# A change to a kernel

A Trainium2 kernel in Tile. Each change is traced through the code before it is run; then its result is given, and at the end why.

## The inputs

From the reference program:

~~~python
D_MODEL = 1024
BATCH = 1
SEQ = 512
DEPTH = 1
HEAD_DIM = 64
MIX_WIDTH = D_MODEL
NSA_WIDTH = MIX_WIDTH // 2
DSA_WIDTH = MIX_WIDTH - NSA_WIDTH
NSA_HEADS = NSA_WIDTH // HEAD_DIM
NSA_KV_HEADS = 2
NSA_KV_W = NSA_KV_HEADS * HEAD_DIM
DSA_HEADS = DSA_WIDTH // HEAD_DIM
DSA_KV_HEADS = 2
DSA_KV_W = DSA_KV_HEADS * HEAD_DIM
IDX_HEADS = 4
IDX_DIM = 64
CMP_BLOCK = 32
CMP_STRIDE = 16
CMP_HIDDEN = 256
SEL_BLOCK = 64
SEL_TOPN = 16
WINDOW = 512
DSA_TOPK_MAX = 256
ROPE_THETA = 10000.0
EPS = 1e-6
Q_BLOCK = 128
SEL_Q_BLOCK = 64
NEG = -1e30
FORCE = 1e6
ATTN_SCALE = HEAD_DIM ** -0.5
IN_WIDTHS = (NSA_WIDTH, NSA_KV_W, NSA_KV_W, NSA_KV_W, NSA_KV_W, NSA_KV_W, NSA_KV_W,
             3 * NSA_HEADS, NSA_WIDTH,
             DSA_WIDTH, DSA_KV_W, DSA_KV_W, IDX_HEADS * IDX_DIM, IDX_DIM, IDX_HEADS, DSA_WIDTH)
IN_COLS = sum(IN_WIDTHS)
kernel_name = "hymba_nsa_dsa_hybrid_layer"
_drawn_inputs = setup_inputs
def setup_inputs(seed: int = 0) -> dict:
    key = jax.random.key(seed)
    k = jax.random.split(key, 18)
    L = DEPTH
    Dh = HEAD_DIM
    def nrm(kk, shape, scale):
        return jax.random.normal(kk, shape, jnp.float32) * scale
    def gain(kk, n):
        return 1.0 + 0.01 * jax.random.normal(kk, (L, n), jnp.float32)
    return {
        "x": nrm(k[0], (BATCH, SEQ, D_MODEL), 1.0),
        "norm_gain": gain(k[1], D_MODEL),
        "w_in": nrm(k[2], (L, D_MODEL, IN_COLS), D_MODEL ** -0.5),
        "nsa_q_gain": gain(k[3], Dh),
        "nsa_kc_gain": gain(k[4], Dh),
        "nsa_ks_gain": gain(k[5], Dh),
        "nsa_kw_gain": gain(k[6], Dh),
        "cmp_pe_k": nrm(k[7], (L, CMP_BLOCK, Dh), 0.1),
        "cmp_k_w1": nrm(k[8], (L, CMP_BLOCK * Dh, CMP_HIDDEN), (CMP_BLOCK * Dh) ** -0.5),
        "cmp_k_b1": nrm(k[9], (L, CMP_HIDDEN), 0.01),
        "cmp_k_w2": nrm(k[10], (L, CMP_HIDDEN, Dh), CMP_HIDDEN ** -0.5),
        "cmp_pe_v": nrm(k[11], (L, CMP_BLOCK, Dh), 0.1),
        "cmp_v_w1": nrm(k[12], (L, CMP_BLOCK * Dh, CMP_HIDDEN), (CMP_BLOCK * Dh) ** -0.5),
        "cmp_v_b1": nrm(k[13], (L, CMP_HIDDEN), 0.01),
        "cmp_v_w2": nrm(k[14], (L, CMP_HIDDEN, Dh), CMP_HIDDEN ** -0.5),
        "dsa_q_gain": gain(k[15], Dh),
        "dsa_k_gain": gain(k[16], Dh),
        "w_out": nrm(k[17], (L, MIX_WIDTH, D_MODEL), MIX_WIDTH ** -0.5),
    }
def setup_inputs(seed=0):
    import zlib
    import numpy as np
    out = dict(_drawn_inputs(seed))
    spreads = {}
    factors = {'norm_gain': 8.0,
     'nsa_q_gain': 8.0,
     'nsa_kc_gain': 32.863,
     'nsa_ks_gain': 8.0,
     'nsa_kw_gain': 8.0,
     'cmp_pe_k': 8.0,
     'cmp_k_b1': 30.566,
     'cmp_pe_v': 12.589,
     'cmp_v_b1': 64.0,
     'dsa_q_gain': 8.0,
     'dsa_k_gain': 8.0}
    for name, (base, spread) in spreads.items():
        noise = np.random.default_rng([zlib.crc32(name.encode()), seed]).standard_normal(out[name].shape)
        drawn = base * np.exp(spread * noise) if base else spread * noise
        out[name] = __import__('jax').numpy.asarray(drawn.astype(out[name].dtype))
    for name, factor in factors.items():
        out[name] = (out[name] * factor).astype(out[name].dtype)
    return out
~~~

## The kernel

This version passes the check below. Parts that the changes do not touch are left out, as marked.

~~~python
import itertools
from collections import defaultdict
from contextlib import ExitStack
import concourse.bass as bass
import concourse.tile as tile
from concourse import mybir
from concourse._compat import with_exitstack
F32 = mybir.dt.float32
F32R = mybir.dt.float32r
BF16 = mybir.dt.bfloat16
I32 = mybir.dt.int32
AF = mybir.ActivationFunctionType
ALU = mybir.AluOpType
S, D, HD = 512, 1024, 64
NT = S // 128
KB = D // 128
NEG = -1e30
EPS = 1e-6
SCALE = HD ** -0.5
TOPK = 128
CMP_BLOCK, CMP_STRIDE = 32, 16
NCMP = (S - CMP_BLOCK) // CMP_STRIDE + 1
CHUNKS = [
# ... lines 24 to 37 left out
WCOLS = {}
WOFF = {}
# ... lines 40 to 44 left out
WTOT = _o
WMAX = max(n for name, n in WCOLS.items() if name != "I")
C_ID = 0
C_COS = 128
C_SIN = C_COS + NT * HD
C_TRI = C_SIN + NT * HD
C_CMASK = C_TRI + 128
C_VALID = C_CMASK + NT * 32
C_CCOS = C_VALID + 2
C_CSIN = C_CCOS + HD
C_TOT = C_CSIN + HD
ARENA = 2824
ARENA_R = 5376
WARM = 9
RTB = 4
COST = 1 / 2400
TBUFS, AHEAD, LAG = 3, 3, 2
WDVE, WMOD = 3, 5
R0, X0, L0 = 1.0, 0.5, 2.0
W1MOD = 5
RA, X1, X2, X3, X4 = 0.2, 0.32, 0.4, 0.5, 0.2
PAUSE, LEAD, RAWB, W1B = 2.0, 8.0, 4, 8
MAGIC = float(0x5F3759DF)
LATENCY = {
# ... lines 69 to 71 left out
    ("Pool", "PE"): 145, ("Pool", "DVE"): 75, ("Pool", "Activation"): 80, ("Pool", "Pool"): 97,
    ("SP", "PE"): 900, ("SP", "DVE"): 950, ("SP", "Activation"): 900, ("SP", "Pool"): 950,
}
URGENT, SOON = 3000, 300
PE_URGENT, PE_SOON = 200, 60
ROUNDS = 3
PORT = 10
AGAIN = 45, 112, 0
def set_order(tc):
    insts = [i for i in tc.nc.cur_bb.bb.instructions if hasattr(i, "outs") and len(list(i.outs))]
    count = len(insts)
    eng = [str(i.engine).split(".")[-1] for i in insts]
    before = [set() for _ in insts]
    def aps(i):
        return [(w, ap) for w, l in ((False, i.ins), (True, i.outs)) for ap in l if hasattr(ap, "bass_ap")]
    def free(ap):
        n = 1
        for _, d in list(ap.ap)[1:]:
            n *= d
        return n
    def cost(i, e):
# ... lines 93 to 98 left out
        if e == "PE":
            wide = len(ins) > 1 and str(ins[0].dtype).endswith("float32") and not i.is_transpose
            slow = 2 if "warm" in acc[0][1].bass_ap.tensor.name or "warm" in acc[-1][1].bass_ap.tensor.name else 1
            return max(108, slow * n * (4 if wide else 1) * 0.425 + 12), 0
# ... lines 103 to 110 left out
    def reads_bank(i, e):
        if e != "Activation":
            return None
        return any(bass.MemoryType.PSUM in str(getattr(ap.bass_ap.tensor, "space", "")) for w, ap in aps(i) if not w)
    def shared(i, e):
        reads = [ap for w, ap in aps(i) if not w and free(ap) > 1]
        bank = any(bass.MemoryType.PSUM in str(getattr(ap.bass_ap.tensor, "space", "")) for ap in reads)
        reads = [ap for ap in reads if bass.MemoryType.PSUM not in str(getattr(ap.bass_ap.tensor, "space", ""))]
        if e == "Pool":
            return "Memset" not in type(i).__name__
        name = type(i).__name__
        if e != "DVE" or any(x in name for x in ("Max", "MatchReplace", "Reciprocal", "Custom", "Memset")):
            return False
        return len(reads) > 1 or len(reads) == 1 and not bank and any(x in name for x in ("TensorCopy", "TensorScalarPtr"))
# ... lines 125 to 150 left out
    for bufs, names in ring.values():
# ... lines 152 to 162 left out
    after = [[] for _ in insts]
# ... lines 164 to 172 left out
    sums = [len(list(i.outs)) > 1 for i in insts]
    def gap(j, k):
        return 0 if eng[j] == eng[k] == "PE" else LATENCY.get((eng[j], eng[k]), 120)
# ... lines 176 to 232 left out
    for e in ("PE", "DVE", "Activation", "Pool", "SP"):
        for j, k in zip(order[e], order[e][1:]):
            tc.add_manual_dep(insts[k], insts[j].name, mybir.DependencyInfo(
                mybir.DependencyClass.NoSync, mybir.DependencyReason.DATA), reason="set_order")
@with_exitstack
def tile_hybrid_layer(ctx, tc, xT, x, ng, win, gains, peT, w1, b1, w2, wout, cst, out):
    nc = tc.nc
    PSUM = bass.MemoryType.PSUM
    const = ctx.enter_context(tc.tile_pool(name="const", bufs=1))
    wp = ctx.enter_context(tc.tile_pool(name="wp", bufs=2))
    b8 = ctx.enter_context(tc.tile_pool(name="b8", bufs=1))
    work = ctx.enter_context(tc.tile_pool(name="work", bufs=2))
    psum = ctx.enter_context(tc.tile_pool(name="psum", bufs=2, space=PSUM))
    BANKS = {"mm": 2, "S": 2, "T": 2, "O": 2}
    def ps(tag, name):
        return psum.tile([128, 512], F32, tag=tag, name=name, bufs=BANKS[tag])
    arenas = {}
    for dt, n, nm in ((F32, ARENA, "arena"), (F32R, ARENA_R, "arena_r")):
        arenas[dt] = [const.tile([128, n], dt, tag=nm, name=nm), 0]
    def carve(shape, dt):
        n = 1
        for d in shape:
            n *= d
        w = n // 2 if dt == BF16 else n
        a = arenas[F32R if dt == F32R else F32]
        v = a[0][:, a[1]:a[1] + w]
        a[1] += w
        if dt == BF16:
            v = v.bitcast(dt)
        if len(shape) == 1:
            return v
        names = "abcde"[:len(shape)]
        return v.rearrange("p (" + " ".join(names) + ") -> p " + " ".join(names), **dict(zip(names[:-1], shape[:-1])))
# ... lines 266 to 268 left out
    for part in ("hi", "lo"):
        hT[part] = const.tile([128, KB, S], F32R, tag="hT" + part, name="hT" + part)
    def load_raw(src, shape, name, where=None):
        tag, bufs = where or ("raw", RAWB)
        v = wp.tile(shape, F32, tag=tag, name=name, bufs=bufs)
        nc.sync.dma_start(v, src)
        return v
    lo_turn = [0]
    def split(raw, hi, lo, engine=None):
        nc.scalar.copy(hi, raw)
        if engine is None:
            lo_turn[0] += 1
            engine = nc.vector if lo_turn[0] % WMOD == 0 else nc.gpsimd
        engine.tensor_tensor(lo, raw, hi.bitcast(F32), op=ALU.subtract)
    W = {}
    def queue_chunk(name):
        n = WCOLS[name]
        hi = wp.tile([128, KB, WMAX], F32R, tag="whi", name="whi_" + name)
        lo = wp.tile([128, KB, WMAX], F32R, tag="wlo", name="wlo_" + name)
        src = win[:, WOFF[name]:WOFF[name] + KB * n].rearrange("p (k c) -> p k c", k=KB)
        for i in range(4):
            sl = slice(2 * i, 2 * i + 2)
            raw = load_raw(src[:, sl, :], [128, 2, n], f"raw_{name}{i}")
            split(raw, hi[:, sl, :n], lo[:, sl, :n])
        W[name] = (hi[:, :, :n], lo[:, :, :n])
    def proj(out_ps, w, t):
        hi, lo = w
        tsl = slice(t * 128, (t + 1) * 128)
        for k in range(KB):
            for a, b in ((hT["hi"], hi), (hT["hi"], lo), (hT["lo"], hi)):
                nc.tensor.matmul(out_ps, a[:, k, tsl], b[:, k, :],
                                 start=(k == 0 and b is hi and a is hT["hi"]),
                                 stop=(k == KB - 1 and a is hT["lo"]))
            yield 3 * COST * out_ps.shape[-1]
    def projT(out_ps, w, c0):
        hi, lo = w
        csl = slice(c0, c0 + 128)
        for k in range(KB):
            for a, b in ((hT["hi"], hi), (hT["lo"], hi), (hT["hi"], lo)):
                nc.tensor.matmul(out_ps, b[:, k, csl], a[:, k, :],
                                 start=(k == 0 and b is hi and a is hT["hi"]),
                                 stop=(k == KB - 1 and b is lo))
            yield 3 * COST * S
    def rsqrt(y, a, n, p=128, tag="nw", magic=MAGIC):
        yi = work.tile([128, 16], I32, tag=tag + "i", name=tag + "i", bufs=2)[:p, :n]
        t = work.tile([128, 16], F32, tag=tag + "t", name=tag + "t", bufs=2)[:p, :n]
        ah = work.tile([128, 16], F32, tag=tag + "a", name=tag + "a", bufs=2)[:p, :n]
        nc.vector.tensor_scalar(yi, a.bitcast(I32), 1, None, op0=ALU.logical_shift_right)
        nc.vector.tensor_scalar(yi, yi, -1.0, magic, op0=ALU.mult, op1=ALU.add)
        nc.vector.tensor_scalar(ah, a, -0.5, None, op0=ALU.mult)
        cur = yi.bitcast(F32)
        for _ in range(3):
            nc.vector.tensor_tensor(t, cur, cur, op=ALU.mult)
            nc.vector.tensor_tensor(t, t, ah, op=ALU.mult)
            nc.vector.scalar_tensor_tensor(y, t, 1.5, cur, op0=ALU.add, op1=ALU.mult)
            cur = y
    tri = carve([S + 384], BF16)
    nc.vector.memset(tri, 0.0)
    warm = ps("O", "warm")
    for _ in range(WARM):
        nc.tensor.matmul(warm, tri[:, :128], tri[:, :S], start=True, stop=True)
    ones = carve([1], F32)
    nc.vector.memset(ones, 1.0)
    nc.scalar.activation(ones, ones, AF.Square)
    nI = WCOLS["I"]
    hi = wp.tile([128, KB, 352], F32R, tag="whiI", name="whi_I", bufs=1)[:, :, :nI]
    lo = wp.tile([128, KB, 352], F32R, tag="wloI", name="wlo_I", bufs=1)[:, :, :nI]
    src = win[:, WOFF["I"]:WOFF["I"] + KB * nI].rearrange("p (k c) -> p k c", k=KB)
    Ips = [ps("mm" if t < 2 else "S", f"I_{t}") for t in range(NT)]
    NI = [92 if t == 0 else nI for t in range(NT)]
    for k0, k1 in ((0, 1), (1, 2), (2, 4), (4, 6), (6, 8)):
        sl = slice(k0, k1)
        xraw = load_raw(xT[:, sl, :], [128, k1 - k0, S], f"xT{k0}", where=("four", 4))
        raw = load_raw(src[:, sl, :], [128, k1 - k0, nI], f"raw_I{k0}", where=("raw", RAWB))
        for k in range(k0, k1):
            r = xraw[:, k - k0, :]
            nc.scalar.activation(hT["hi"][:, k, :], r, AF.Copy, scale=ngt[:, k:k + 1])
            nc.vector.scalar_tensor_tensor(hT["lo"][:, k, :], r, ngt[:, k:k + 1],
                                           hT["hi"][:, k, :].bitcast(F32), op0=ALU.mult, op1=ALU.subtract)
            split(raw[:, k - k0, :], hi[:, k, :], lo[:, k, :], nc.vector)
            for a, b in ((hT["hi"], hi), (hT["lo"], hi), (hT["hi"], lo)):
                for t in range(NT):
                    nc.tensor.matmul(Ips[t][:, :NI[t]], a[:, k, t * 128:(t + 1) * 128], b[:, k, :NI[t]],
                                     start=(k == 0 and b is hi and a is hT["hi"]), stop=(k == KB - 1 and b is lo))
    vx = carve([NT], F32)
    rstd = carve([NT], F32)
    epsv = carve([NT], F32)
    epsh = carve([NT], F32)
    rrow = carve([S], F32)
    def x_stats():
        for t in range(NT):
            xn = load_raw(x[t * 128:(t + 1) * 128, :], [128, D], f"xn{t}", where=("four", 4))
            nc.scalar.activation(xn, xn, AF.Square, accum_out=vx[:, t:t + 1])
        nc.vector.tensor_scalar(vx, vx, 1.0 / D, EPS, op0=ALU.mult, op1=ALU.add)
        nc.vector.tensor_scalar(epsv, vx, EPS, None, op0=ALU.mult)
        nc.vector.tensor_scalar(epsh, vx, EPS * HD, None, op0=ALU.mult)
        rsqrt(rstd, vx, NT)
    x_stats()
    cs = carve([C_TOT], F32)
    nc.sync.dma_start(cs, cst)
    ident = cs[:, C_ID:C_ID + 128]
    cosd = cs[:, C_COS:C_COS + NT * HD].rearrange("p (t d) -> p t d", t=NT)
    sind = cs[:, C_SIN:C_SIN + NT * HD].rearrange("p (t d) -> p t d", t=NT)
    nc.gpsimd.tensor_copy(tri[:, S - 128:S], cs[:, C_TRI:C_TRI + 128])
    cmask = cs[:, C_CMASK:C_CMASK + NT * 32].rearrange("p (t c) -> p t c", t=NT)
    valid = cs[:, C_VALID:C_VALID + 1]
    ccos = cs[:64, C_CCOS:C_CCOS + HD]
    csin = cs[:64, C_CSIN:C_CSIN + HD]
    def gain(j, name):
        gn = work.tile([128, 1, 2 * HD], F32, tag="gkc" if j == 5 else "gn", name="gn_" + name, bufs=2)
        nc.sync.dma_start(gn, gains[j:j + 1, :].partition_broadcast(128))
        return gn
    def tables(j, name):
        gn = gain(j, name)
        c = work.tile([128, NT, HD], F32, tag="tabc", name="tabc_" + name, bufs=2)
        s = work.tile([128, NT, HD], F32, tag="tabs", name="tabs_" + name, bufs=2)
        nc.gpsimd.tensor_tensor(c, cosd, gn[:, :, :HD].to_broadcast([128, NT, HD]), op=ALU.mult)
        nc.gpsimd.tensor_tensor(s, sind, gn[:, :, HD:].to_broadcast([128, NT, HD]), op=ALU.mult)
        return c, s
    def swap(ap):
        return ap.rearrange("p h (a d) -> p h a d", a=2)[:, :, ::-1, :]
    def rope(dst, src_ps, nh, ct, st, p=128, add=None, tag="rt", wide=4):
        t1 = work.tile([128, wide, HD], F32, tag=tag + "1", name=tag + "1", bufs=RTB if tag == "rt" else 1)[:p, :nh, :]
        t2 = work.tile([128, wide, HD], F32, tag=tag + "2", name=tag + "2", bufs=RTB if tag == "rt" else 1)[:p, :nh, :]
        v = src_ps.rearrange("p (h d) -> p h d", h=nh)
        nc.vector.tensor_tensor(t1, v, ct, op=ALU.mult)
        nc.vector.tensor_tensor(t2.rearrange("p h (a d) -> p h a d", a=2), swap(v),
                                st.rearrange("p h (a d) -> p h a d", a=2), op=ALU.mult)
        (add or nc.gpsimd).tensor_tensor(dst, t1, t2, op=ALU.add)
    def sumsq(ss, src_ps, nh):
        for h in range(nh):
            sq = work.tile([128, HD], F32, tag="sq", name="sq", bufs=1)
            nc.scalar.activation(sq, src_ps[:, h * HD:(h + 1) * HD], AF.Square, accum_out=ss[:, h:h + 1])
    def row_stats():
        p = ps("T", "rrow_ps")
        for t in range(NT):
            nc.tensor.transpose(p[:, t * 128:(t + 1) * 128], rstd[:, t:t + 1].to_broadcast([128, 128]), ident)
        nc.scalar.copy(rrow, p)
    def norm_scale(R, ss, nh):
        a = work.tile([128, NT, 4], F32, tag="na", name="na", bufs=2)[:, :, :nh]
        y = work.tile([128, 16], F32, tag="ny", name="ny", bufs=2)[:, :NT * nh]
        af = work.tile([128, 16], F32, tag="naf", name="naf", bufs=2)[:, :NT * nh]
        af3 = af.rearrange("p (t h) -> p t h", t=NT)
        nc.vector.tensor_scalar(a, ss, 1.0 / HD, None, op0=ALU.mult)
        nc.vector.tensor_tensor(af3, a, epsv[:, :, None].to_broadcast([128, NT, nh]), op=ALU.add)
        rsqrt(y, af, NT * nh)
        y3 = y.rearrange("p (t h) -> p t h", t=NT)
        for t in reversed(range(NT)):
            nc.gpsimd.tensor_tensor(R[:, t], R[:, t], y3[:, t, :, None].to_broadcast([128, nh, HD]), op=ALU.mult)
    def norm_of(y, ss, nh):
        af = work.tile([128, 16], F32, tag="naf", name="naf", bufs=2)
        nc.vector.tensor_tensor(af.rearrange("p (t h) -> p t h", t=NT), ss, epsh[:, :, None].to_broadcast([128, NT, nh]),
                                op=ALU.add)
        rsqrt(y.rearrange("p t h -> p (t h)"), af, NT * nh, magic=MAGIC - 2.0 ** 31)
    def kstack(dst, R, h0, nh, back=False):
        p = ps("T", "kT_ps")
        for t in range(NT):
            c = (NT - 1 - t if back else t) * 128
            nc.tensor.transpose(p[:nh * HD, c:c + 128], R[:, t, h0:h0 + nh, :], ident)
        for g in range(nh):
            src_ = p[g * HD:(g + 1) * HD, :]
            nc.scalar.copy(dst[g][0:64], src_)
            nc.vector.tensor_tensor(dst[g][64:128], src_, dst[g][0:64].bitcast(F32), op=ALU.subtract)
    qbufs = []
    for i in range(2):
        qb = carve([2, 4, 128], F32R)
        nc.gpsimd.memset(qb[64:128, 1].bitcast(F32), 0.0)
        qbufs.append(qb)
    qcount = [0]
    def qstack(R, t):
        p = ps("S", "qT_ps")
# ... lines 440 to 451 left out
    ridx = b8.tile([128, NT, 5, HD], F32, tag="ridx", name="ridx")
    rest = work.tile([128, NT, 28], F32, tag="rest", name="rest", bufs=1)
# ... lines 454 to 462 left out
    wi = carve([NT, 4], F32)
# ... lines 464 to 467 left out
    nc.vector.scalar_tensor_tensor(wi, wi, 0.5, rb.to_broadcast([128, NT, 4]), op0=ALU.mult, op1=ALU.mult)
# ... lines 469 to 472 left out
    kdi = b8.tile([128, 3, S], F32R, tag="kdi", name="kdi")
    mbias = {0: tri[:, S - 128:S]}
    scores = b8.tile([128, 1152], F32, tag="scores", name="scores")
    masks = b8.tile([128, 1152], BF16, tag="masks", name="masks")
    def indexer():
# ... lines 478 to 481 left out
        for i in (3, 2, 1):
# ... lines 483 to 485 left out
            s0 = 64 * i * (i + 1) - 128
            sc = scores[:, s0:s0 + n]
            for h in range(4):
                p = ps("S", f"idx{i}{h}")
                nc.tensor.matmul(p[:, :n], q[:, 0, h, :], kdi[:, 2, :n], start=True, stop=False)
                nc.tensor.matmul(p[:, :n], q[:, 1, h, :], kdi[:, 2, :n], start=False, stop=True)
                rl = p[:, :n]
                nc.scalar.activation(rl, rl, AF.Relu, scale=SCALE)
                if h == 0:
                    nc.vector.tensor_scalar(sc, rl, wi[:, i, 0:1], None, op0=ALU.mult)
                else:
                    nc.vector.scalar_tensor_tensor(sc, rl, wi[:, i, h:h + 1], sc, op0=ALU.mult, op1=ALU.add)
                yield 2 * COST * n
            nc.vector.tensor_tensor(sc[:, n - 128:], sc[:, n - 128:], tri[:, S - 128:S], op=ALU.add)
            m8 = work.tile([128, 8], F32, tag="m8", name="m8", bufs=1)
            for _ in range(TOPK // 8):
                nc.vector.max(m8, sc)
                nc.vector.match_replace(sc, m8, sc, -3e38)
            mbias[i] = masks[:, s0:s0 + n]
            nc.vector.tensor_scalar(mbias[i], sc, -2e38, NEG, op0=ALU.is_gt, op1=ALU.mult)
    pet = carve([2, 16], F32)
    nc.sync.dma_start(pet, peT)
    b1r = work.tile([64, 2, 256], F32, tag="b1r", name="b1r", bufs=1)
    nc.sync.dma_start(b1r, b1.rearrange("(o a) b -> o a b", o=1).partition_broadcast(64))
    w2t = carve([2, 2, HD], F32)
    nc.sync.dma_start(w2t, w2)
    gkc = gain(5, "kc")
    vall = carve([NT * 4 + 2, 2, HD], F32R)
    vsw = vall[:, :NT * 4].rearrange("p (t b) s d -> p t b s d", t=NT)
    vcs = vall[:, NT * 4:]
    kn = [b8.tile([128, 2 * S + 32], F32R, tag=f"kn{g}", name=f"kn{g}") for g in range(2)]
    K_CMP, K_SEL = S, S + 32
    diag = carve([4, 128], BF16)
    nc.gpsimd.memset(diag, 0.0)
    for h in range(4):
        nc.gpsimd.memset(diag[32 * h:32 * h + 32, h], 1.0)
    w1t = {}
    FSs = {}
    def load_w1(kv):
        for j in range(8):
            raw = load_raw(w1[:, kv, 2 * j:2 * j + 2, :], [128, 2, 256], f"raw_w1{kv}{j}")
            w1t[kv, j] = [wp.tile([128, 2, 256], F32R, tag=f"w1{x}", name=f"w1{x}{kv}{j}", bufs=W1B) for x in "hl"]
            split(raw, *w1t[kv, j], nc.vector if j % W1MOD == 0 else nc.gpsimd)
    def chunk_C(kv):
        p = ps("mm", f"C_{kv}")
        for k, c in enumerate(projT(p, W["C"], 128 * kv)):
            if kv == 0 and k == 6:
                row_stats()
            yield c
        kt2 = work.tile([128, 2, S // 2], F32, tag="t2k", name="kt2", bufs=2)
        pp = p.rearrange("p (m a) -> p a m", a=2)
        rr = rrow.rearrange("p (m a) -> p a m", a=2)
        for g in range(2):
            for a in range(2):
                nc.vector.tensor_tensor(kt2[64 * a:64 * a + 64, g, :], pp[64 * g:64 * g + 64, a, :],
                                        rr[64 * a:64 * a + 64, a, :], op=ALU.mult)
        FF = b8.tile([128, 16, 2, 32], F32, tag="FF", name="FF")
        FS = b8.tile([128, 16, 2, 64], F32R, tag=f"FS{kv}", name=f"FS{kv}")
        nc.gpsimd.memset(FF[:, :, :, NCMP:], 0.0)
        for g in range(2):
            for half in range(2):
                js = slice(8 * half, 8 * half + 8)
                src_ = kt2[:, g, 8 * half:8 * half + 8 * NCMP].rearrange("p (c j) -> p j c", j=8)
                nc.gpsimd.tensor_tensor(FF[:, js, g, :NCMP], src_,
                                        pet[:, kv, js, None].to_broadcast([128, 8, NCMP]), op=ALU.add)
        f = FF.rearrange("p j g c -> p j (g c)")
        nc.scalar.copy(FS[:, :, 0], f)
        nc.vector.tensor_tensor(FS[:, :, 1], f, FS[:, :, 0].bitcast(F32), op=ALU.subtract)
        FSs[kv] = FS
    def hidden(kv):
        FS = FSs[kv]
        scr = work.tile([64, 2, 256], F32, tag="t2k", name="scr", bufs=2)
        u, th = scr[:, 0], scr[:, 1]
        hid = ps("O", f"hid{kv}")
        for jj in range(16):
            f = FS[:, jj].rearrange("p a c -> p (a c)")
            for x in range(2):
                nc.tensor.matmul(hid[:, :256], f, w1t[kv, jj // 2][x][:, jj % 2],
                                 start=(jj == 0 and x == 0), stop=(jj == 15 and x == 1))
            if jj % 2:
                yield 0.43
        nc.scalar.copy(th, hid[64:128, :256])
        nc.vector.tensor_tensor(u, hid[:64, :256], b1r[:, kv], op=ALU.add)
        nc.vector.tensor_tensor(u, u, th, op=ALU.add)
        nc.scalar.activation(th, u, AF.Tanh, scale=0.5)
        nc.vector.scalar_tensor_tensor(u, th, 1.0, u, op0=ALU.add, op1=ALU.mult)
        FSs[kv] = (hid, u)
    def hidden1(kv):
        hid, u = FSs[kv]
        for half in range(2):
            nc.tensor.transpose(hid[:, 256 + 64 * half:320 + 64 * half], u[:, 128 * half:128 * half + 128], ident[:64, :64])
        src_ = hid[:, 256:384].rearrange("p (a g c) -> p a g c", a=2, g=2)
        rep = 4 if kv else 1
        uT = work.tile([128, 512], F32, tag="uT", name="uT", bufs=1)[:, :128 * rep]
        uT = uT.rearrange("p (a g r c) -> p a g r c", a=2, g=2, r=rep)
        for half in range(2):
            nc.scalar.copy(uT[:, half], src_[:, half, :, None, :].to_broadcast([128, 2, rep, 32]))
        FSs[kv] = (hid, uT)
        yield 0.2
    def hidden2(kv):
        hid, uT = FSs[kv]
        if kv:
            for g in range(2):
                for half in range(2):
                    nc.tensor.matmul(hid[:, 384 + 64 * g:448 + 64 * g], uT[:, half, g].rearrange("p r c -> p (r c)"),
                                     w2t[:, kv, half], start=(half == 0), stop=(half == 1))
        else:
            c2 = hid[:64, 384:448]
            for half in range(2):
                nc.tensor.matmul(c2, uT[:, half].rearrange("p g r c -> p (g r c)"), w2t[:, kv, half],
                                 start=(half == 0), stop=(half == 1))
        yield 0.4
        if kv == 0:
            kscr = work.tile([128, 512], F32, tag="t2k", name="kscr", bufs=2)[:64]
            kc = kscr[:, 0:64]
            nc.scalar.activation(kc, c2, AF.Copy, scale=0.5)
            sq = kscr[:, 64:128]
            ss = work.tile([64, 1], F32, tag="kss", name="kss", bufs=1)
            y = work.tile([64, 1], F32, tag="ky", name="ky", bufs=1)
            nc.scalar.activation(sq, kc, AF.Square, accum_out=ss)
            nc.vector.tensor_scalar(ss, ss, 1.0 / HD, EPS, op0=ALU.mult, op1=ALU.add)
            rsqrt(y, ss, 1, p=64, tag="nk")
            cg = kscr[:, 128:256].rearrange("p (a b) -> p a b", a=2)
            nc.gpsimd.tensor_tensor(cg[:, 0], ccos, gkc[:64, 0, :HD], op=ALU.mult)
            nc.gpsimd.tensor_tensor(cg[:, 1], csin, gkc[:64, 0, HD:], op=ALU.mult)
            kr = kscr[:, 256:320].rearrange("p (a b) -> p a b", a=1)
            rope(kr, kc, 1, cg[:, 0:1], cg[:, 1:2], p=64, tag="rk", wide=1)
            kr = kscr[:, 256:320]
            nc.gpsimd.tensor_scalar(kr, kr, y[:, 0:1], 1.0, op0=ALU.mult, op1=ALU.mult)
            FSs["kr"] = kr
        else:
            for g in range(2):
                c2 = hid[:, 384 + 64 * g:448 + 64 * g]
                nc.scalar.activation(vcs[:, g, 0], c2, AF.Copy, scale=0.5)
                nc.vector.scalar_tensor_tensor(vcs[:, g, 1], c2, 0.5, vcs[:, g, 0].bitcast(F32),
                                               op0=ALU.mult, op1=ALU.subtract)
    def hidden3():
        kp = ps("S", "kc_ps")[:64, :64]
        nc.tensor.transpose(kp, FSs["kr"], ident[:64, :64])
        for g in range(2):
            dst = kn[g][:, K_CMP:K_CMP + 32]
            src_ = kp[:, 32 * g:32 * g + 32]
            nc.scalar.copy(dst[0:64], src_)
            nc.vector.tensor_tensor(dst[64:128], src_, dst[0:64].bitcast(F32), op=ALU.subtract)
        yield 0.1
    ST = {}
    def heads_of(p, ss, t, R, nh, tab):
        sumsq(ss[:, t, :nh], p, nh)
        rope(R[:, t], p, nh, tab[0][:, t:t + 1, :].to_broadcast([128, nh, HD]),
             tab[1][:, t:t + 1, :].to_broadcast([128, nh, HD]))
    def values_of(p, t, dst):
        src_ = p.rearrange("p (c d) -> p c d", d=HD)
        nc.scalar.activation(dst[:, :, 0, :], src_, AF.Copy, scale=rstd[:, t:t + 1])
        nc.vector.scalar_tensor_tensor(dst[:, :, 1, :], src_, rstd[:, t:t + 1], dst[:, :, 0, :].bitcast(F32),
                                       op0=ALU.mult, op1=ALU.subtract)
    def chunk(name, evac, done=None, first=None, after=()):
        if first:
            first()
        for t in range(NT):
            p = ps("mm", f"{name}_{t}")
            yield from proj(p[:, :256], W[name], t)
            evac(p[:, :256], t)
            if t == NT - 1 and done:
                done()
            if t in after:
                yield from after[t]
    def sums(name):
        return work.tile([128, NT, 4], F32, tag="ss", name="ss_" + name, bufs=3)
    def b1_first():
        queue_chunk("B2")
        load_w1(0)
        ST["kb_raw"] = [work.tile([128, NT, 2, HD], F32, tag="m2", name=f"kb_raw{b}", bufs=2) for b in range(2)]
        ST["ss_kb"] = [sums(f"kb{b}")[:, :, :2] for b in range(2)]
        ST["tab_kb"] = [tables(1, "ks"), tables(2, "kw")]
    def b1_evac(p, t):
        for b in range(2):
            heads_of(p[:, 128 * b:128 * b + 128], ST["ss_kb"][b], t, ST["kb_raw"][b], 2, ST["tab_kb"][b])
    def b1_done():
        for b in range(2):
            norm_scale(ST["kb_raw"][b], ST["ss_kb"][b], 2)
    def kb_stack():
        for b in range(2):
            kstack([k[:, 0:S] if b else k[:, K_SEL:] for k in kn], ST["kb_raw"][b], 0, 2, back=bool(b))
            yield 0.4
    vd = carve([NT, 2, 2, HD], F32R)
    def e_first():
        ST["kd_raw"] = work.tile([128, NT, 2, HD], F32, tag="m2", name="kd_raw", bufs=2)
        ST["ss_kd"] = sums("kd")[:, :, :2]
        ST["tab_kd"] = tables(4, "kd")
    def e_evac(p, t):
        heads_of(p[:, :128], ST["ss_kd"], t, ST["kd_raw"], 2, ST["tab_kd"])
        values_of(p[:, 128:256], t, vd[:, t])
    def kd_stack():
        kstack([kdi[:, 0, :], kdi[:, 1, :]], ST["kd_raw"], 0, 2)
        yield 0.4
    Rs = {}
    rs = {(key, g): carve([NT, 4], F32) for key in "qd" for g in range(2)}
    def queries(name, key, j, g, nxt, after=()):
        def first():
            if nxt:
                queue_chunk(nxt)
            if g == 0:
                ST["tab" + key] = tables(j, key)
            Rs[key, g] = b8.tile([128, NT, 4, HD], F32, tag=f"R_{key}{g}", name=f"R_{key}{g}")
            ST["ss" + name] = sums(name)
        return chunk(name, lambda p, t: heads_of(p, ST["ss" + name], t, Rs[key, g], 4, ST["tab" + key]),
                     lambda: norm_of(rs[key, g], ST["ss" + name], 4), first, after)
    zs = []
    def zchunk(j, nxt):
        if nxt:
            queue_chunk(nxt)
        if j % 2 == 0:
            zs.append(b8.tile([128, 4, S], F32, tag=f"z{j // 2}", name=f"z{j // 2}"))
# ... lines 699 to 710 left out
    def softmax_of(u, h, src_, mask):
        n = src_.shape[-1]
        if h == 0:
            tag, bufs = ("pc", AHEAD + 1) if n == 32 else ("P0", 4) if u.name[:2] == "n0" else ("P", AHEAD + 1)
            u.P = work.tile([128, 4, n], F32, tag=tag, name="P_" + u.name, bufs=bufs)
# ... lines 716 to 733 left out
    def scores_of(p, q, h, k):
        nc.tensor.matmul(p, q[:, 0, h, :], k, start=True, stop=False)
        nc.tensor.matmul(p, q[:, 1, h, :], k, start=False, stop=True)
    def softmax_steps(k, parts):
        u = parts[0][0]
        n = k.shape[-1]
        for h in range(4):
            p = ps("S", "s_" + u.name)[:, :n]
            scores_of(p, u.q[0], h, k)
            for v, cols, mask in parts:
                softmax_of(v, h, p[:, cols], mask)
            yield 2 * COST * n
    def compressed_steps(u, k, mask):
        p = ps("S", "sc_" + u.name)
        for h in range(4):
            scores_of(p[:, 32 * h:32 * h + 32], u.q[0], h, k)
        for h in range(4):
            softmax_of(u, h, p[:, 32 * h:32 * h + 32], mask)
        yield 0.86
    def transposed(u, j, parts):
        p = ps("T", "T_" + u.name)
        ph = work.tile([128, 512], F32R, tag="pth", name="pth", bufs=TBUFS)
        pl = work.tile([128, 512], F32R, tag="ptl", name="ptl", bufs=TBUFS)
        if u.b == 2:
            nc.tensor.transpose(p[:, :128], u.P.rearrange("p h c -> p (h c)"), ident)
            pd = work.tile([128, 4, 128], F32, tag="t2k", name="pd", bufs=2)
# ... lines 760 to 769 left out
    def times_values(u, j, *parts):
# ... lines 771 to 776 left out
        if end:
            if u.dst is None:
                u.dst = work.tile([128, 2, 128], F32, tag="od", name="od_" + u.name, bufs=2)
# ... lines 780 to 783 left out
    def pv_steps(u, parts):
        for j in range(len(u.v) if u else LAG):
            if u:
                transposed(u, j, parts)
                yield 0.43
            if len(parts) > LAG or not u:
                blk = parts.pop(0)
                end = times_values(*blk)
                yield 0.43
                if end:
                    yield blk[0]
    def combine(o, dst):
        tmp = work.tile([128, 2, 128], F32, tag="ot", name="ot", bufs=2)
        ov = o.rearrange("p (a b q) -> p a b q", a=2, b=2)
        for b in range(2):
            nc.scalar.copy(dst[b * 64:(b + 1) * 64], ov[0:64, :, b, :])
            nc.scalar.copy(tmp[b * 64:(b + 1) * 64], ov[64:128, :, b, :])
        nc.gpsimd.tensor_tensor(dst, dst, tmp, op=ALU.add)
    on = b8.tile([128, NT, 2, 2, 128], F32, tag="on", name="on")
# ... lines 803 to 846 left out
    def q_steps(u):
        if u.newq:
            kind, i, g = u.newq
            u.q[0] = qstack(Rs["q" if kind == "n" else "d", g], i)
            yield 0.2
    def interleave(a, b, na, nb):
        x = y = 0
        a, b = iter(a), iter(b)
# ... lines 855 to 889 left out
    def load_wout(ks):
        def piece(k, hi, lo):
            for c in range(2):
                csl = slice(c * 512, c * 512 + 512)
                raw = load_raw(wout[:, k:k + 1, csl], [128, 1, 512], f"wor{k}{c}")
                if c < WDVE:
                    nc.scalar.copy(hi[:, csl], raw[:, 0, :])
                    nc.gpsimd.tensor_tensor(lo[:, csl], raw[:, 0, :], hi[:, csl].bitcast(F32), op=ALU.subtract)
                else:
                    split(raw[:, 0, :], hi[:, csl], lo[:, csl], nc.vector if c else nc.gpsimd)
            wo[k] = (hi, lo)
        if ks[0] < 4:
            hi = wp.tile([128, 2, D], F32R, tag="whi", name=f"wohi{ks[0]}")
            lo = wp.tile([128, 2, D], F32R, tag="wlo", name=f"wolo{ks[0]}")
        else:
            hi = const.tile([128, 4, D], F32R, tag="hThi", name="wohi")
            lo = const.tile([128, 4, D], F32R, tag="hTlo", name="wolo")
        for x, k in enumerate(ks):
            piece(k, hi[:, x], lo[:, x])
    def mix(half, i, g):
        o = on[:, i, g] if half == 0 else od[f"{i}{g}"]
        m = b8.tile([128, 2, 2, 128], F32R, tag=f"mx{half}{g}", name="mx", bufs=2)
        z = zs[half][:, 2 * g:2 * g + 2, i * 128:(i + 1) * 128]
        nc.gpsimd.tensor_tensor(o, o, z, op=ALU.mult)
        nc.scalar.copy(m[:, 0], o)
        (nc.vector if half else nc.gpsimd).tensor_tensor(m[:, 1], o, m[:, 0].bitcast(F32), op=ALU.subtract)
        for k in range(2):
            mxs[i, 4 * half + 2 * g + k] = (m[:, 0, k], m[:, 1, k])
    outs = {}
    def out_half(i, half):
        isl = slice(i * 128, (i + 1) * 128)
        if half == 0:
            cols = [(0, 512, "mm"), (512, 1024, "mm")] if i else [(0, 512, "mm"), (512, 768, "mm"), (768, 1024, "S")]
            outs[i] = [(slice(a0, a1), ps(tag, f"out{i}{c}")[:, :a1 - a0]) for c, (a0, a1, tag) in enumerate(cols)]
            outs[i, "x"] = [load_raw(x[isl, c * 512:c * 512 + 512], [128, 512], f"xres{i}{c}", where=("t2k", 2))
                            for c in range(2)]
        for csl, p in outs[i]:
            for k in range(4 * half, 4 * half + 4):
                hi, lo = wo[k]
                mx = mxs[i, k]
                for a, b in ((mx[0], hi), (mx[0], lo), (mx[1], hi)):
                    nc.tensor.matmul(p, a, b[:, csl], start=(k == 0 and b is hi and a is mx[0]),
                                     stop=(k == 7 and a is mx[1]))
                yield 3 * COST * (csl.stop - csl.start)
            if half:
                x0 = csl.start % 512
                xr = outs[i, "x"][csl.start // 512][:, x0:x0 + csl.stop - csl.start]
                nc.vector.tensor_tensor(xr, p, xr, op=ALU.add)
                nc.sync.dma_start(out[isl, csl], xr)
    def weave(att, until, fill, ratio, extra=0.0, lead=0.0):
        att = iter(att)
        jobs = itertools.chain.from_iterable(fill)
        def run(credit):
            while credit > 0:
                f = next(jobs, None)
                if f is None:
                    break
                credit -= f
            return credit
        credit = run(lead)
        for c in att:
            if isinstance(c, Unit):
                if c.name == until:
                    break
                continue
            credit = run(credit + c * ratio + extra)
        run(1e9)
    def call(f, *a):
        def g():
            f(*a)
            return
            yield
        return g()
    nothing = lambda: None
    weave((), None, [chunk_C(0)], 1.0)
    weave(indexer(), None, [
        chunk_C(1),
        chunk("B1", b1_evac, b1_done, b1_first),
    ], R0, X0, L0)
    weave((), None, [
        call(queue_chunk, "Q1"),
        chunk("B2", lambda p, t: values_of(p, t, vsw[:, t])),
        hidden(0),
        kb_stack(),
# ... lines 974 to 981 left out
    for i in (3, 2, 1, 0):
        for g in range(2):
            units += units_of("d", i, g, lambda i=i, g=g: mix(1, i, g))
    att = attention(units)
    weave(att, "n000", [
        queries("Q2", "q", 0, 1, "E", {0: hidden3(), 1: hidden1(1), 3: hidden2(1)}),
        call(queue_chunk, "D1"),
        chunk("E", e_evac, lambda: norm_scale(ST["kd_raw"], ST["ss_kd"], 2), e_first),
        queries("D1", "d", 3, 0, "D2"),
        kd_stack(),
        queries("D2", "d", 3, 1, "Z0"),
    ], RA, X1, LEAD)
    weave(att, "n010", [
        zchunk(0, "Z1"),
# ... lines 996 to 1013 left out
    def tile_k(a):
        return np.ascontiguousarray(a.reshape(a.shape[0] // 128, 128, -1).transpose(1, 0, 2))
# ... lines 1016 to 1043 left out
def _constants():
    import numpy as np
    half = HD // 2
    inv = (np.float32(10000.0) ** (-np.arange(half, dtype=np.float32) / np.float32(half))).astype(np.float32)
    def tab(pos):
        ang = pos.astype(np.float32)[:, None] * inv[None, :]
        c, s = np.cos(ang), np.sin(ang)
        return np.concatenate([c, c], 1), np.concatenate([-s, s], 1)
# ... lines 1052 to 1063 left out
    cp = np.tile(cc, 2) * CMP_STRIDE + CMP_BLOCK - 1
# ... lines 1065 to 1068 left out
_INS = ["xT", "x", "ng", "win", "gains", "peT", "w1", "b1", "w2", "wout", "cst"]
def kernel(**inputs):
# ... lines 1071 to 1076 left out
    for name in _INS:
        a = lay[name]
        arrays[f"in_{name}_dram"] = a
        args.append(nc.dram_tensor(f"in_{name}_dram", a.shape, mybir.dt.from_np(a.dtype), kind="ExternalInput").ap())
    o = nc.dram_tensor("out_0_dram", (1, S, D), F32, kind="ExternalOutput").ap()
# ... lines 1082 to 1086 left out
~~~

## The check

Each version is built for the chip and then run in the instruction-level simulator with its race detector on. The run must end, and the outputs must be finite and agree with the reference within bounds. A version can fail by a data race, a semaphore race, a deadlock, NaN or inf, wrong values, a read of memory that it has not written, or a refusal by the build. The simulator fills memory that was never written with NaN and refuses most reads of bytes that still belong to an earlier tile. Tile gives a tile its slot at its first write; tiles of one tag take their slots in the order in which the code first writes them, while other ready work may be reordered; a deadlock over slots is found when the kernel is built.

## Change 1, to the kernel above

~~~diff
--- before.py
+++ after.py
@@ -53,13 +53,13 @@
 C_CCOS = C_VALID + 2
 C_CSIN = C_CCOS + HD
 C_TOT = C_CSIN + HD
-ARENA = 2824
+ARENA = 2824 + 1536
 ARENA_R = 5376
 WARM = 9
 RTB = 4
 COST = 1 / 2400
 TBUFS, AHEAD, LAG = 3, 3, 2
-WDVE, WMOD = 3, 5
+WDVE, WMOD = 3, 500
 R0, X0, L0 = 1.0, 0.5, 2.0
 W1MOD = 5
 RA, X1, X2, X3, X4 = 0.2, 0.32, 0.4, 0.5, 0.2
@@ -75,6 +75,7 @@
 URGENT, SOON = 3000, 300
 PE_URGENT, PE_SOON = 200, 60
 ROUNDS = 3
+LO_DVE = ("C", "B1")
 PORT = 10
 AGAIN = 45, 112, 0
 def set_order(tc):
@@ -289,7 +290,7 @@
         for i in range(4):
             sl = slice(2 * i, 2 * i + 2)
             raw = load_raw(src[:, sl, :], [128, 2, n], f"raw_{name}{i}")
-            split(raw, hi[:, sl, :n], lo[:, sl, :n])
+            split(raw, hi[:, sl, :n], lo[:, sl, :n], nc.vector if name in LO_DVE else nc.gpsimd)
         W[name] = (hi[:, :, :n], lo[:, :, :n])
     def proj(out_ps, w, t):
         hi, lo = w
@@ -309,18 +310,19 @@
                                  start=(k == 0 and b is hi and a is hT["hi"]),
                                  stop=(k == KB - 1 and b is lo))
             yield 3 * COST * S
-    def rsqrt(y, a, n, p=128, tag="nw", magic=MAGIC):
+    def rsqrt(y, a, n, p=128, tag="nw", magic=MAGIC, div=1.0, engine=None):
+        e = engine or nc.gpsimd
         yi = work.tile([128, 16], I32, tag=tag + "i", name=tag + "i", bufs=2)[:p, :n]
         t = work.tile([128, 16], F32, tag=tag + "t", name=tag + "t", bufs=2)[:p, :n]
         ah = work.tile([128, 16], F32, tag=tag + "a", name=tag + "a", bufs=2)[:p, :n]
-        nc.vector.tensor_scalar(yi, a.bitcast(I32), 1, None, op0=ALU.logical_shift_right)
-        nc.vector.tensor_scalar(yi, yi, -1.0, magic, op0=ALU.mult, op1=ALU.add)
-        nc.vector.tensor_scalar(ah, a, -0.5, None, op0=ALU.mult)
+        e.tensor_scalar(yi, a.bitcast(I32), -0.5, magic, op0=ALU.mult, op1=ALU.add)
+        e.tensor_scalar(ah, a, -0.5 / div, 1.0, op0=ALU.mult, op1=ALU.mult)
         cur = yi.bitcast(F32)
         for _ in range(3):
-            nc.vector.tensor_tensor(t, cur, cur, op=ALU.mult)
-            nc.vector.tensor_tensor(t, t, ah, op=ALU.mult)
-            nc.vector.scalar_tensor_tensor(y, t, 1.5, cur, op0=ALU.add, op1=ALU.mult)
+            e.tensor_tensor(t, cur, cur, op=ALU.mult)
+            e.tensor_tensor(t, t, ah, op=ALU.mult)
+            e.tensor_scalar(t, t, 1.5, 1.0, op0=ALU.add, op1=ALU.mult)
+            e.tensor_tensor(y, t, cur, op=ALU.mult)
             cur = y
     tri = carve([S + 384], BF16)
     nc.vector.memset(tri, 0.0)
@@ -362,7 +364,7 @@
         nc.vector.tensor_scalar(vx, vx, 1.0 / D, EPS, op0=ALU.mult, op1=ALU.add)
         nc.vector.tensor_scalar(epsv, vx, EPS, None, op0=ALU.mult)
         nc.vector.tensor_scalar(epsh, vx, EPS * HD, None, op0=ALU.mult)
-        rsqrt(rstd, vx, NT)
+        rsqrt(rstd, vx, NT, engine=nc.vector)
     x_stats()
     cs = carve([C_TOT], F32)
     nc.sync.dma_start(cs, cst)
@@ -374,14 +376,18 @@
     valid = cs[:, C_VALID:C_VALID + 1]
     ccos = cs[:64, C_CCOS:C_CCOS + HD]
     csin = cs[:64, C_CSIN:C_CSIN + HD]
+    gns = carve([4, 2 * HD], F32)
+    tabs = carve([2, 2, NT, HD], F32)
+    gturn, tturn = [0], [0]
     def gain(j, name):
-        gn = work.tile([128, 1, 2 * HD], F32, tag="gkc" if j == 5 else "gn", name="gn_" + name, bufs=2)
+        gn = gns[:, gturn[0] % 3, None, :] if j != 5 else gns[:, 3, None, :]
+        gturn[0] += j != 5
         nc.sync.dma_start(gn, gains[j:j + 1, :].partition_broadcast(128))
         return gn
     def tables(j, name):
         gn = gain(j, name)
-        c = work.tile([128, NT, HD], F32, tag="tabc", name="tabc_" + name, bufs=2)
-        s = work.tile([128, NT, HD], F32, tag="tabs", name="tabs_" + name, bufs=2)
+        c, s = (tabs[:, tturn[0] % 2, x] for x in range(2))
+        tturn[0] += 1
         nc.gpsimd.tensor_tensor(c, cosd, gn[:, :, :HD].to_broadcast([128, NT, HD]), op=ALU.mult)
         nc.gpsimd.tensor_tensor(s, sind, gn[:, :, HD:].to_broadcast([128, NT, HD]), op=ALU.mult)
         return c, s
@@ -404,20 +410,21 @@
         for t in range(NT):
             nc.tensor.transpose(p[:, t * 128:(t + 1) * 128], rstd[:, t:t + 1].to_broadcast([128, 128]), ident)
         nc.scalar.copy(rrow, p)
-    def norm_scale(R, ss, nh):
-        a = work.tile([128, NT, 4], F32, tag="na", name="na", bufs=2)[:, :, :nh]
-        y = work.tile([128, 16], F32, tag="ny", name="ny", bufs=2)[:, :NT * nh]
-        af = work.tile([128, 16], F32, tag="naf", name="naf", bufs=2)[:, :NT * nh]
-        af3 = af.rearrange("p (t h) -> p t h", t=NT)
-        nc.vector.tensor_scalar(a, ss, 1.0 / HD, None, op0=ALU.mult)
-        nc.vector.tensor_tensor(af3, a, epsv[:, :, None].to_broadcast([128, NT, nh]), op=ALU.add)
-        rsqrt(y, af, NT * nh)
+    def norm_scale(Rs_, ss):
+        n = 2 * len(Rs_)
+        y = work.tile([128, 16], F32, tag="ny", name="ny", bufs=2)[:, :NT * n]
+        af = work.tile([128, 16], F32, tag="naf", name="naf", bufs=2)[:, :NT * n]
+        nc.gpsimd.tensor_tensor(af.rearrange("p (t h) -> p t h", t=NT), ss, epsh[:, :, None].to_broadcast([128, NT, n]),
+                                op=ALU.add)
+        rsqrt(y, af, NT * n, div=HD, magic=MAGIC + 3 * 2.0 ** 23)
         y3 = y.rearrange("p (t h) -> p t h", t=NT)
-        for t in reversed(range(NT)):
-            nc.gpsimd.tensor_tensor(R[:, t], R[:, t], y3[:, t, :, None].to_broadcast([128, nh, HD]), op=ALU.mult)
+        for b, R in enumerate(Rs_):
+            for t in reversed(range(NT)):
+                nc.gpsimd.tensor_tensor(R[:, t], R[:, t], y3[:, t, 2 * b:2 * b + 2, None].to_broadcast([128, 2, HD]),
+                                        op=ALU.mult)
     def norm_of(y, ss, nh):
         af = work.tile([128, 16], F32, tag="naf", name="naf", bufs=2)
-        nc.vector.tensor_tensor(af.rearrange("p (t h) -> p t h", t=NT), ss, epsh[:, :, None].to_broadcast([128, NT, nh]),
+        nc.gpsimd.tensor_tensor(af.rearrange("p (t h) -> p t h", t=NT), ss, epsh[:, :, None].to_broadcast([128, NT, nh]),
                                 op=ALU.add)
         rsqrt(y.rearrange("p t h -> p (t h)"), af, NT * nh, magic=MAGIC - 2.0 ** 31)
     def kstack(dst, R, h0, nh, back=False):
@@ -492,11 +499,10 @@
                 rl = p[:, :n]
                 nc.scalar.activation(rl, rl, AF.Relu, scale=SCALE)
                 if h == 0:
-                    nc.vector.tensor_scalar(sc, rl, wi[:, i, 0:1], None, op0=ALU.mult)
+                    nc.vector.scalar_tensor_tensor(sc, rl, wi[:, i, 0:1], tri[:, S - n:S], op0=ALU.mult, op1=ALU.add)
                 else:
                     nc.vector.scalar_tensor_tensor(sc, rl, wi[:, i, h:h + 1], sc, op0=ALU.mult, op1=ALU.add)
                 yield 2 * COST * n
-            nc.vector.tensor_tensor(sc[:, n - 128:], sc[:, n - 128:], tri[:, S - 128:S], op=ALU.add)
             m8 = work.tile([128, 8], F32, tag="m8", name="m8", bufs=1)
             for _ in range(TOPK // 8):
                 nc.vector.max(m8, sc)
@@ -525,7 +531,7 @@
         for j in range(8):
             raw = load_raw(w1[:, kv, 2 * j:2 * j + 2, :], [128, 2, 256], f"raw_w1{kv}{j}")
             w1t[kv, j] = [wp.tile([128, 2, 256], F32R, tag=f"w1{x}", name=f"w1{x}{kv}{j}", bufs=W1B) for x in "hl"]
-            split(raw, *w1t[kv, j], nc.vector if j % W1MOD == 0 else nc.gpsimd)
+            split(raw, *w1t[kv, j], nc.gpsimd)
     def chunk_C(kv):
         p = ps("mm", f"C_{kv}")
         for k, c in enumerate(projT(p, W["C"], 128 * kv)):
@@ -550,12 +556,12 @@
                                         pet[:, kv, js, None].to_broadcast([128, 8, NCMP]), op=ALU.add)
         f = FF.rearrange("p j g c -> p j (g c)")
         nc.scalar.copy(FS[:, :, 0], f)
-        nc.vector.tensor_tensor(FS[:, :, 1], f, FS[:, :, 0].bitcast(F32), op=ALU.subtract)
+        nc.gpsimd.tensor_tensor(FS[:, :, 1], f, FS[:, :, 0].bitcast(F32), op=ALU.subtract)
         FSs[kv] = FS
     def hidden(kv):
         FS = FSs[kv]
         scr = work.tile([64, 2, 256], F32, tag="t2k", name="scr", bufs=2)
-        u, th = scr[:, 0], scr[:, 1]
+        u = scr[:, 0]
         hid = ps("O", f"hid{kv}")
         for jj in range(16):
             f = FS[:, jj].rearrange("p a c -> p (a c)")
@@ -564,9 +570,9 @@
                                  start=(jj == 0 and x == 0), stop=(jj == 15 and x == 1))
             if jj % 2:
                 yield 0.43
-        nc.scalar.copy(th, hid[64:128, :256])
-        nc.vector.tensor_tensor(u, hid[:64, :256], b1r[:, kv], op=ALU.add)
-        nc.vector.tensor_tensor(u, u, th, op=ALU.add)
+        th = hid[:64, :256]
+        nc.vector.tensor_tensor(u, th, b1r[:, kv], op=ALU.add)
+        nc.vector.tensor_tensor(u, hid[64:128, :256], u, op=ALU.add)
         nc.scalar.activation(th, u, AF.Tanh, scale=0.5)
         nc.vector.scalar_tensor_tensor(u, th, 1.0, u, op0=ALU.add, op1=ALU.mult)
         FSs[kv] = (hid, u)
@@ -603,7 +609,7 @@
             ss = work.tile([64, 1], F32, tag="kss", name="kss", bufs=1)
             y = work.tile([64, 1], F32, tag="ky", name="ky", bufs=1)
             nc.scalar.activation(sq, kc, AF.Square, accum_out=ss)
-            nc.vector.tensor_scalar(ss, ss, 1.0 / HD, EPS, op0=ALU.mult, op1=ALU.add)
+            nc.gpsimd.tensor_scalar(ss, ss, 1.0 / HD, EPS, op0=ALU.mult, op1=ALU.add)
             rsqrt(y, ss, 1, p=64, tag="nk")
             cg = kscr[:, 128:256].rearrange("p (a b) -> p a b", a=2)
             nc.gpsimd.tensor_tensor(cg[:, 0], ccos, gkc[:64, 0, :HD], op=ALU.mult)
@@ -655,14 +661,13 @@
         queue_chunk("B2")
         load_w1(0)
         ST["kb_raw"] = [work.tile([128, NT, 2, HD], F32, tag="m2", name=f"kb_raw{b}", bufs=2) for b in range(2)]
-        ST["ss_kb"] = [sums(f"kb{b}")[:, :, :2] for b in range(2)]
+        ST["ss_kb"] = sums("kb")
         ST["tab_kb"] = [tables(1, "ks"), tables(2, "kw")]
     def b1_evac(p, t):
         for b in range(2):
-            heads_of(p[:, 128 * b:128 * b + 128], ST["ss_kb"][b], t, ST["kb_raw"][b], 2, ST["tab_kb"][b])
+            heads_of(p[:, 128 * b:128 * b + 128], ST["ss_kb"][:, :, 2 * b:2 * b + 2], t, ST["kb_raw"][b], 2, ST["tab_kb"][b])
     def b1_done():
-        for b in range(2):
-            norm_scale(ST["kb_raw"][b], ST["ss_kb"][b], 2)
+        norm_scale(ST["kb_raw"], ST["ss_kb"])
     def kb_stack():
         for b in range(2):
             kstack([k[:, 0:S] if b else k[:, K_SEL:] for k in kn], ST["kb_raw"][b], 0, 2, back=bool(b))
@@ -912,7 +917,7 @@
         z = zs[half][:, 2 * g:2 * g + 2, i * 128:(i + 1) * 128]
         nc.gpsimd.tensor_tensor(o, o, z, op=ALU.mult)
         nc.scalar.copy(m[:, 0], o)
-        (nc.vector if half else nc.gpsimd).tensor_tensor(m[:, 1], o, m[:, 0].bitcast(F32), op=ALU.subtract)
+        nc.gpsimd.tensor_tensor(m[:, 1], o, m[:, 0].bitcast(F32), op=ALU.subtract)
         for k in range(2):
             mxs[i, 4 * half + 2 * g + k] = (m[:, 0, k], m[:, 1, k])
     outs = {}
@@ -986,7 +991,7 @@
     weave(att, "n000", [
         queries("Q2", "q", 0, 1, "E", {0: hidden3(), 1: hidden1(1), 3: hidden2(1)}),
         call(queue_chunk, "D1"),
-        chunk("E", e_evac, lambda: norm_scale(ST["kd_raw"], ST["ss_kd"], 2), e_first),
+        chunk("E", e_evac, lambda: norm_scale([ST["kd_raw"]], ST["ss_kd"]), e_first),
         queries("D1", "d", 3, 0, "D2"),
         kd_stack(),
         queries("D2", "d", 3, 1, "Z0"),
~~~

### Trace

**1. The diff in order, no judgement yet.**
- `ARENA` grows by 1536 floats. `WMOD` becomes 500, and `LO_DVE` is new.
- `queue_chunk`: the `lo` subtraction goes to `nc.vector` for C and B1, otherwise to `nc.gpsimd`.
- `rsqrt`: engine argument (default GpSimd), `div`, one-instruction seed, two instructions in place of `scalar_tensor_tensor`. `x_stats` stays on Vector.
- `gain`/`tables`: pool tags `gn`, `gkc`, `tabc`, `tabs` become arena carvings `gns` (3 turns plus slot 3) and `tabs` (2 turns).
- `norm_scale`: takes a list, uses `epsh`, drops tag `na`. `norm_of`: the add moves to GpSimd.
- `indexer`: the triangle is folded into head 0 through `tri[:, S - n:S]`.
- `load_w1`, `FS`, `mix`: subtractions move to GpSimd.
- `hidden`: `th` moves to PSUM `hid[:64, :256]`, and the copy is dropped.
- `hidden2`: the `ss` affine moves to GpSimd.
- `b1_*`: one `sums("kb")` tile serves two branches.

**2. Arena space.** `gns` is 4 × 128 = 512 floats and `tabs` is 2 × 2 × 4 × 64 = 1024, together 1536, exactly the growth. In bytes that is 6144 per partition. The removed tags held 2 × 512 (`gn`) + 2 × 512 (`gkc`) + 2 × 1024 (`tabc`) + 2 × 1024 (`tabs`) = 6144. `na` also goes, so SBUF use does not grow.

**3. Shapes of the carvings.** `gns[:, k, None, :]` is [128, 1, 128], the shape of the old `gn` tile, so the DMA and `gn[:, :, :HD].to_broadcast` keep their shapes. `tabs[:, k, x]` is [128, 4, 64], as `c` and `s` were. The generator yields two items for `c, s`.

**4. Is a table overwritten, in code order, before its last reader?** A pool slot waited for every accessor; a fixed region is protected only in traced order.
- `b1_first` makes ks and kw, in slots a and b. Every `b1_evac` is traced in that weave, whose closing `run(1e9)` drains the jobs.
- The q tables take slot a later. Q1 and Q2 read them (`g == 0` creates).
- `e_first` takes slot b; kw's readers are all traced.
- D1 takes slot a after Q2 and E, because `chain.from_iterable(fill)` runs chunks one after another. D2 reads the same tables.

Any earlier call in an omitted line shifts the parity only. Tile orders the resulting write after the traced reads.

**5. `gns`.** Each turn is written by the sync DMA and read by the two `nc.gpsimd.tensor_tensor` directly after. The fourth gain reuses turn 0 with its readers already traced. `gkc` has slot 3 alone (`j == 5` does not advance), so its read in `hidden2(0)` finds its own bytes.

**6. `rsqrt` seed.** The int32 bits times -0.5 plus MAGIC are formed in fp32. The bits of 1.0, 1065353216, give about 1064786400, a float near 0.966. fp32 spacing there is 64 to 128 units, far below the seed's own error, and three Newton rounds follow. The dropped shift only lost half a unit. With `MAGIC - 2**31` the seed is near -1.08e9, inside int32, a negative float as before; the rounds keep the sign. The round computes `t = cur²·ah`, then `(t + 1.5)·1.0`, then `t·cur`, the former product.

**7. Legality on GpSimd.** Inputs are `af`, `ss`, `epsh`, `y` and the work tiles `yi`, `t`, `ah`: all SBUF. The Trainium skill's PSUM page bars GpSimd from PSUM, and no moved instruction names a bank. `scalar_tensor_tensor` is avoided there; `tensor_scalar` with two scalars is already issued on GpSimd for `kr`. Every chained read is a tracked dependency of Tile, so the eight cores' overlap is covered by its waits. The int32 form on GpSimd has no printed precedent; the skill says its ordinary elementwise path computes in fp32, which is what the seed needs.

**8. `norm_scale` arithmetic.** Formerly y = (ss/64 + EPS·vx)^-½. Now af = ss + 64·EPS·vx = 64 times that, and the target is (af/64)^-½ = 8·af^-½. The seed adds 3·2^23, exactly a factor 8, and 1622628831 stays below 2^31. `ah = -0.5/64·af` matches. For kb n = 4, so 16 columns fill `af`; for kd n = 2, so 8 columns and `ss_kd` is [128, 4, 2].

**9. `b1_evac` columns.** Branch b writes `ss[:, t, 2b:2b+2]`, covering all four columns over t = 0..3, and `y3[:, t, 2b:2b+2]` reads its own pair. Tag `ss` sees one tile fewer over its 3 slots.

**10. Indexer.** Offsets 0, 256, 640 for i = 1, 2, 3 in the 1152-wide `scores` fit n = 256, 384, 512. For i = 3, `tri[:, 0:512]` is 384 zeros and the triangle; for i = 1, `tri[:, 256:512]` is 128 zeros and the triangle. Zeros come from `nc.vector.memset(tri, 0.0)`, the triangle from the earlier GpSimd copy. Would adding the mask first change the choice? `mbias[0]` shows the triangle is an additive mask; its large negative entries absorb head terms in either order, and valid entries gain zero. Rows of i ≥ 1 have at least 129 valid keys for TOPK 128, so masked entries are never picked. Only `rl` is in PSUM; a bf16 `tri` added to fp32 `sc` was already read by the removed line.

**11. `hidden` in PSUM.** `u = hid[:64] + b1r`, then `hid[64:128] + u`: one PSUM and one SBUF input each, so the skill's limit of one PSUM tensor input holds, and no two SBUF inputs start in different quadrants. A PSUM input at 64 beside an SBUF input at 0 also appears in `kstack` with g = 1. Tanh then writes fp32 to `hid[:64, :256]` after `u`, whose readers of that range are finished. The final op reads `th` from PSUM and `u` from SBUF.

**12. Does a later PE write harm `th`?** `hidden1` transposes `u` into columns 256 to 383 of the same bank, so it depends on the last read of `th`. `hidden2` uses 384 to 511. Start flags clear bits, not data, and no matmul accumulates onto `th`. The unused half of `scr` has no reader left.

**13. Remaining moves.** `split` on GpSimd reads SBUF `raw` and `hi`; `FS[:, :, 1]` reads `FF` and `FS`; `mix` reads `o` and `m`. Ring tags keep their allocation order. `set_order`'s dependency lines are left out; rewriting arena regions is not new, since `qbufs` are carved and kept as alternating buffers.

**14. Weighing.** No step left a fault. The riskiest new access is the reused `tabs` region, closed by the sequential `chain.from_iterable(fill)` and the drained weave. The residual doubt is the int32 seed on GpSimd and slot order under the shifted engine load. The forecast is a pass.

Verdict before the run: it passes the check (chance of passing: 86 in 100).

### Result

The version passed the check. It also gave the right result on a Trainium2 chip.

## Why change 1 passed

A near version was refused by the build:

~~~text
ValueError: I-865: Engine Pool is invalid for TensorScalarPtr instruction. Must be DVE. A scalar_tensor_tensor runs only on the Vector engine (DVE), and the compiler refuses the program. Use nc.vector.scalar_tensor_tensor
  line 654, in chunk: done()
  line 669, in b1_done: norm_scale(ST["kb_raw"], ST["ss_kb"])
  line 418, in norm_scale: rsqrt(y, af, NT * n, div=HD, magic=MAGIC + 3 * 2.0 ** 23)
  line 324, in rsqrt: e.scalar_tensor_tensor(y, t, 1.5, cur, op0=ALU.add, op1=ALU.mult)
~~~

From that version to this one:

~~~diff
--- before.py
+++ after.py
@@ -322,5 +322,6 @@
             e.tensor_tensor(t, cur, cur, op=ALU.mult)
             e.tensor_tensor(t, t, ah, op=ALU.mult)
-            e.scalar_tensor_tensor(y, t, 1.5, cur, op0=ALU.add, op1=ALU.mult)
+            e.tensor_scalar(t, t, 1.5, 1.0, op0=ALU.add, op1=ALU.mult)
+            e.tensor_tensor(y, t, cur, op=ALU.mult)
             cur = y
     tri = carve([S + 384], BF16)
~~~

The place most easily broken is the default `e = engine or nc.gpsimd` in `rsqrt`, which sends the whole Newton chain to Pool for `norm_scale`, `norm_of` and `hidden2`.

The near version kept `e.scalar_tensor_tensor(y, t, 1.5, cur, op0=ALU.add, op1=ALU.mult)`. Its build stopped with "Engine Pool is invalid for TensorScalarPtr instruction. Must be DVE", reached through `b1_done` and `norm_scale`, at the first `scalar_tensor_tensor` on Pool that the build met.

The rule, that `scalar_tensor_tensor` runs only on DVE, comes from the message.

This version writes `e.tensor_scalar(t, t, 1.5, 1.0, op0=ALU.add, op1=ALU.mult)` and then `e.tensor_tensor(y, t, cur, op=ALU.mult)`. Both forms appear on GpSimd in the passing kernel (`kr` in `hidden2`, many `tensor_tensor` lines), and the value is still (t + 1.5)·cur. In the kernel before the change the same operation stood as `nc.vector.scalar_tensor_tensor`, so the engine protected it. All operands of the moved chain lie in SBUF, so the bar on GpSimd access to PSUM is not met either.

The trace in hindsight. Step 7 decided the point that the near run tests: "`scalar_tensor_tensor` is avoided there". It gave no rule for that, and step 14 ranked the `tabs` reuse as riskiest, whereas the near run failed on the engine of one instruction. Recounted and correct: 6144 bytes, 1622628831, the score offsets 0, 256 and 640, and 129 valid keys. Step 4 (position of Q1), step 10 (`n` in `indexer`) and step 13 (`set_order`) rested partly on left-out lines. The pass, on simulator and chip, settles step 14's doubts about the int32 seed on GpSimd and the slot order.

To carry over. When a helper's instructions move from `nc.vector` to `nc.gpsimd`, check each instruction form for its engine, not only its operands' memory: `scalar_tensor_tensor` is refused on Pool, while here `tensor_scalar` (add, mult) followed by `tensor_tensor` (mult) builds.
